# A change to a kernel

A Trainium2 kernel in raw Bass. Each change is traced through the code before it is run; then its result is given, and at the end why.

## The inputs

From the reference program:

~~~python
D_MODEL = 2048
BATCH = 1
SEQ = 256
DEPTH = 1
GRID_W = 64
CTX_LEN = 256
D_FF = 5632
N_MOD = 9
EPS = 1e-6
HG_WIDTH = D_MODEL // 2
HG_HEADS = 8
HG_DK = HG_WIDTH // HG_HEADS
HG_DV = HG_WIDTH // HG_HEADS
CHUNK = 64
HY_WIDTH = D_MODEL - HG_WIDTH
FILT_EMB = 33
FILT_ORDER = 64
DECAY_TARGET = 1e-2
DECAY_FAST_PCT = 0.3
DECAY_SLOW_PCT = 1.5
COL_Q = 3 * HG_WIDTH
COL_G = 4 * HG_WIDTH
COL_HY = 5 * HG_WIDTH
IN_COLS = 5 * HG_WIDTH + 3 * HY_WIDTH
kernel_name = 'hybrid_hgrn2_hyena_macaron_dit'
F32 = jnp.float32
_drawn_inputs = setup_inputs
def setup_inputs(seed: int = 0) -> dict:
    key = jax.random.key(seed)
    ks = iter(jax.random.split(key, 40))
    def nrm(shape, scale):
        return jax.random.normal(next(ks), shape, F32) * scale
    def gain(shape):
        return 1.0 + nrm(shape, 0.02)
    return {
        'x': nrm((BATCH, SEQ, D_MODEL), 1.0),
        'c': nrm((BATCH, D_MODEL), 1.0),
        'ctx': nrm((BATCH, CTX_LEN, D_MODEL), 1.0),
        'c_ctx': nrm((D_MODEL,), 1.0),
        'ada_w': nrm((DEPTH, D_MODEL, N_MOD * D_MODEL), D_MODEL ** -0.5),
        'ada_b': nrm((DEPTH, N_MOD * D_MODEL), 0.02),
        'norm_ffn1': gain((DEPTH, D_MODEL)),
        'ffn1_w1': nrm((DEPTH, D_MODEL, D_FF), D_MODEL ** -0.5),
        'ffn1_w3': nrm((DEPTH, D_MODEL, D_FF), D_MODEL ** -0.5),
        'ffn1_w2': nrm((DEPTH, D_FF, D_MODEL), D_FF ** -0.5),
        'norm_mix': gain((DEPTH, D_MODEL)),
        'w_in': nrm((DEPTH, D_MODEL, IN_COLS), D_MODEL ** -0.5),
        'hg_lb_logits': nrm((2, DEPTH + 1, HG_WIDTH), 0.5),
        'hg_norm': gain((DEPTH, HG_WIDTH)),
        'hy_conv_w': nrm((DEPTH, 3, 3 * HY_WIDTH), 3 ** -0.5),
        'hy_conv_b': nrm((DEPTH, 3 * HY_WIDTH), 0.02),
        'filt_w1': nrm((DEPTH, FILT_EMB, FILT_ORDER), FILT_EMB ** -0.5),
        'filt_b1': nrm((DEPTH, FILT_ORDER), 0.1),
        'filt_w2': nrm((DEPTH, FILT_ORDER, FILT_ORDER), FILT_ORDER ** -0.5),
        'filt_b2': nrm((DEPTH, FILT_ORDER), 0.1),
        'filt_w3': nrm((DEPTH, FILT_ORDER, FILT_ORDER), FILT_ORDER ** -0.5),
        'filt_b3': nrm((DEPTH, FILT_ORDER), 0.1),
        'filt_freq': 1.0 + nrm((DEPTH, FILT_ORDER), 0.1),
        'filt_w_out': nrm((DEPTH, FILT_ORDER, 4 * HY_WIDTH), FILT_ORDER ** -0.5),
        'hy_d': nrm((DEPTH, 2, HY_WIDTH), 0.1),
        'w_out': nrm((DEPTH, D_MODEL, D_MODEL), D_MODEL ** -0.5),
        'norm_ffn2': gain((DEPTH, D_MODEL)),
        'ffn2_w1': nrm((DEPTH, D_MODEL, D_FF), D_MODEL ** -0.5),
        'ffn2_w3': nrm((DEPTH, D_MODEL, D_FF), D_MODEL ** -0.5),
        'ffn2_w2': nrm((DEPTH, D_FF, D_MODEL), D_FF ** -0.5),
        'final_norm': gain((D_MODEL,)),
    }
def setup_inputs(seed=0):
    import zlib
    import numpy as np
    out = dict(_drawn_inputs(seed))
    spreads = {}
    factors = {'ctx': 3.244,
     'norm_ffn1': 5.679,
     'norm_mix': 4.281,
     'hg_norm': 22.471,
     'hy_conv_b': 64.0,
     'filt_b1': 4.866,
     'filt_b2': 3.637,
     'filt_b3': 4.102,
     'filt_freq': 8.0,
     'norm_ffn2': 22.208,
     'final_norm': 7.88}
    for name, (base, spread) in spreads.items():
        noise = np.random.default_rng([zlib.crc32(name.encode()), seed]).standard_normal(out[name].shape)
        drawn = base * np.exp(spread * noise) if base else spread * noise
        out[name] = __import__('jax').numpy.asarray(drawn.astype(out[name].dtype))
    for name, factor in factors.items():
        out[name] = (out[name] * factor).astype(out[name].dtype)
    return out
~~~

## The kernel

This version passes the check below. Parts that the changes do not touch are left out, as marked.

~~~python
from contextlib import ExitStack
import numpy as np
import concourse.bass as bass
from concourse import mybir
F32 = mybir.dt.float32
F32R = mybir.dt.float32r
I32 = mybir.dt.int32
ACT = mybir.ActivationFunctionType
ALU = mybir.AluOpType
P = 128
D = 2048
KB = D // P
SEQ = 256
CTX = 256
# ... lines 15 to 21 left out
HEADS = 8
PAIRS = HEADS // 2
# ... lines 24 to 29 left out
LEVELS = 8
# ... lines 31 to 36 left out
U_HG = U_CTX + 12 * PAIRS
U_HY = U_HG + 20 * PAIRS
U_OUT = U_HY + 12 * PAIRS
# ... lines 40 to 53 left out
def shape_tables():
# ... lines 55 to 58 left out
    def blocks(m):
        return m.reshape(TB, P, m.shape[1]).transpose(1, 0, 2).reshape(P, -1)
# ... lines 61 to 75 left out
    deltas = np.abs(np.linspace(np.log(1e-2) / 1.5, np.log(1e-2) / 0.3, HY, dtype=np.float32))
    window = blocks(np.exp(-tt[:, None] * deltas)).astype(np.float32)
# ... lines 78 to 89 left out
    def __init__(self, base, it=0, per=0):
        self.base, self.it, self.per = base, it, per
# ... lines 92 to 98 left out
def build(nc, i, out):
    with ExitStack() as life:
        def sem(name):
            return life.enter_context(nc.semaphore(name))
        def sb(name, shape, dt=F32, scope=life):
            return scope.enter_context(nc.sbuf_tensor(name, shape, dt))
# ... lines 105 to 126 left out
        hg_cols = sb("hg_cols", [P, PAIRS, 10])
        hy_cols = sb("hy_cols", [P, PAIRS, 24])
        states = sb("states", [P, PAIRS, 4, DK])
# ... lines 130 to 168 left out
        h1_hi = sb("h1_hi", [P, 2, KB, SEQ], F32R, scope=ffn)
# ... lines 170 to 177 left out
        ck = sb("ck", [P, 2, 2, CTX], scope=con)
# ... lines 179 to 182 left out
        cexp = sb("cexp", [P, 2, 2, CTX], scope=con)
        ckd = sb("ckd", [P, 2, 2, CTX], scope=con)
# ... lines 185 to 192 left out
        mask = sb("mask", [P, 7, P], I32, scope=hgs)
# ... lines 194 to 196 left out
        xa = sb("xa", [P, 2, 2, SEQ], scope=hgs)
        xe = sb("xe", [P, 2, 2, SEQ], scope=hgs)
# ... lines 199 to 278 left out
        STATS, SPLIT = ("sq", "sum", "mean", "root", "rstd"), ("xn", "hi", "lo")
# ... lines 280 to 287 left out
        cs = chain_sems("ctx", ("cur", "gate", "log", "v", "k", "init", "sum", "sumb", "exp", "kd", "tpe", "tok", "st", "stout"))
        xs = chain_sems("hg", ("cur", "gate", "log", "v", "k", "init", "sum", "exp", "kq", "score", "pred",
                               "tpe", "tok", "ope", "osq", "mean", "root", "rstd", "on", "mix"))
        ys = chain_sems("hy", ("cur", "spec", "tab", "cb", "conv", "tpe", "ut", "specfree", "fft", "prod", "yf", "inv", "z"))
        msk_in = sem("msk_in")
        ms = chain_sems("wout", ("hi", "lo", "res"))
        fin = chain_sems("fin", ("o", "tr", "ev", "dma"))
        def load_unit(sy, un, j, src):
# ... lines 296 to 298 left out
            a = src.shape[1]
# ... lines 300 to 327 left out
        def square_block(ac, s, src, kb):
            if kb >= 2:
                ac.wait_ge(s["sum"], kb - 1)
# ... lines 331 to 333 left out
        def sum_block(ve, s, kb, ntok):
            ve.wait_ge(s["sq"], kb + 1)
            if kb == 0:
                nc.vector.tensor_copy(sq_sum[:, 0:ntok], sq[0][:, 0:ntok]).then_inc(s["sum"], 1)
            else:
                ve.wait_ge(s["sum"], kb)
                nc.vector.tensor_tensor(sq_sum[:, 0:ntok], sq_sum[:, 0:ntok], sq[kb % 2][:, 0:ntok],
                                        ALU.add).then_inc(s["sum"], 1)
# ... lines 342 to 348 left out
        def norm_pe(pe, s, ntok):
            pe.wait_ge(s["sum"], KB)
            nc.tensor.matmul(bank[7][:, 0:ntok], ones_d[:], sq_sum[:, 0:ntok], start=True, stop=True).then_inc(s["mean"], 1)
        def modulate_dve(ve, s, which, src, lo, tcs, r0=0, halves_done=1):
            shift = (0, 3, 6)[which]
            ve.wait_ge(s["rstd"], halves_done)
            def scaled(kb):
                if kb >= 2:
                    ve.wait_ge(s["lo"], kb - 1)
                for t, part in enumerate(src):
                    ins = nc.vector.scalar_tensor_tensor(
                        out=xn[kb % 2][:, t * 256:(t + 1) * 256], in0=part[:, kb, :],
                        scalar=scale_a[:, which, kb, tcs[t]:tcs[t] + 1], in1=rstd[:, r0 + t * 256:r0 + (t + 1) * 256],
                        op0=ALU.mult, op1=ALU.mult)
                ins.then_inc(s["xn"], 1)
            scaled(0)
            for kb in range(KB):
# ... lines 366 to 368 left out
                for t in range(len(src)):
                    ins = nc.vector.scalar_tensor_tensor(
                        out=lo(t, kb), in0=xn[kb % 2][:, t * 256:(t + 1) * 256],
                        scalar=mods[:, shift, kb, tcs[t]:tcs[t] + 1], in1=s["hi_ap"](t, kb).bitcast(F32),
                        op0=ALU.add, op1=ALU.subtract)
# ... lines 374 to 387 left out
        def ffn_loops(eng, base, body, loops):
            start = 0
            for count, ada in loops:
                with eng.Fori(0, count) as it:
# ... lines 392 to 445 left out
        def ada_step(ve, ada, it, n, m):
# ... lines 447 to 450 left out
            for t, total in enumerate(ada_tiles(ada, n)):
                done = (ada_x, ada_c)[t]
                if m == 0:
                    nc.vector.tensor_scalar(total, src, silu_c[:, m, t:t + 1], None, ALU.mult).then_inc(done, 1)
                else:
                    ve.wait_ge(done, ada_done(ada, it, n, m))
                    nc.vector.scalar_tensor_tensor(out=total, in0=src, scalar=silu_c[:, m, t:t + 1],
                                                   in1=total, op0=ALU.mult, op1=ALU.add).then_inc(done, 1)
        def wide_landed(eng, m, it):
            eng.wait_ge(wide_in[m % WIDE], (it * (ADA_BODY // WIDE) + (m // WIDE + 1)) * 16)
        def ew_before(m):
            return sum(n % KB not in ADA_PE for n in range(m))
# ... lines 463 to 476 left out
        def ada_vector(ve, src, sums, kb, x_done):
            if kb == 0:
                nc.vector.tensor_scalar(sums[0], src, silu_c[:, kb, 0:1], None, ALU.mult).then_inc(ada_x, 1)
            else:
                ve.wait_ge(ada_x, x_done)
                nc.vector.scalar_tensor_tensor(out=sums[0], in0=src, scalar=silu_c[:, kb, 0:1],
                                               in1=sums[0], op0=ALU.mult, op1=ALU.add).then_inc(ada_x, 1)
        def ada_scalar(ac, src, sums, kb, prod, added):
            if kb:
                ac.wait_ge(ada_add, added)
            nc.scalar.activation(prod if kb else sums[1], src, ACT.Copy, scale=silu_c[:, kb, 1:2]).then_inc(ada_c, 1)
        def ada_gpsimd(po, sums, prod, c_done, added):
            po.wait_ge(ada_c, c_done)
            po.wait_ge(ada_add, added)
            nc.gpsimd.tensor_tensor(sums[1], sums[1], prod, ALU.add).then_inc(ada_add, 1)
        def ada_total(pe, sums, to, streams, fresh):
            for b in range(HALF // P):
                for t in range(streams):
                    ins = nc.tensor.matmul(bank[to][:, 2 * b + t:2 * b + t + 1], sums[t][:, b * P:(b + 1) * P],
# ... lines 496 to 552 left out
        def ffn_act(ac, s, base, g, g_hi, ntok, loops, norm, res):
# ... lines 554 to 563 left out
            def step(un, j, at, c):
                round_unit(ac, un, j + AHEAD)
                if j in (at[0], at[2]):
                    silu(un, j, at.index(j) // 2, c)
                if j in (at[1], at[3]):
                    ghi(at.index(j) // 2, c)
# ... lines 570 to 585 left out
        def ffn_dve(ve, s, base, g, g_hi, g_lo, ntok, res, gt, loops, norm):
            ve.sem_inc(s["bfree"], KB)
            downs = DOWN[ntok]
            def gmul(un, j, sub, c):
                ve.wait_ge(w_used, used(un, j))
                for b in range(2):
                    n = 2 * sub + b
                    ve.wait_ge(s["silu"], c * FBLK + (n + 1))
                    nc.vector.tensor_tensor(g[n], g[n], up_bank(2 + b, ntok), ALU.mult).then_inc(s["gmul"], 1)
# ... lines 595 to 598 left out
            def add(un, j, jj, c, norm=None):
                if jj == 0:
                    ve.wait_ge(s["bfree"], c * KB + KB)
                for q in range(2):
# ... lines 603 to 607 left out
                    for t, part in enumerate(res):
                        ins = nc.vector.scalar_tensor_tensor(
                            out=part[:, d, :], in0=bank[downs[d % len(downs)]][:, t * 256:(t + 1) * 256],
                            scalar=gate[:, gt, d, t:t + 1], in1=part[:, d, :], op0=ALU.mult, op1=ALU.add)
# ... lines 612 to 614 left out
            def step(un, j, at, c):
                if j in (at[1], at[3]):
                    gmul(un, j, at.index(j) // 2, c)
                    glo(at.index(j) // 2, c)
# ... lines 619 to 622 left out
            def body(un, c, ada, it):
                for j in range(24):
# ... lines 625 to 627 left out
                    if 4 <= j < 12:
                        add(un, j, j - 4, c)
# ... lines 630 to 634 left out
            for j in range(8):
                if un.number(j + AHEAD) < U_END:
                    rest_unit(ve, un, j + AHEAD)
                add(un, j, j, N_CHUNK - 1, norm)
            sum_block(ve, norm, KB - 1, ntok)
        def as_rows(ap, n):
            return ap.rearrange("(n p) -> n p", p=P) if len(ap.shape) == 1 else ap
# ... lines 642 to 659 left out
        def _(sy):
            for tile, r, n, src in ROWS:
                sy.dma_start(rows[tile][r:r + n, :], as_rows(src, n)).then_inc(small_in, 16)
            sy.dma_start(ident[:], i["t_ident"]).then_inc(small_in, 16)
            sy.dma_start(emb[:], i["t_emb"]).then_inc(small_in, 16)
            sy.dma_start(fw1[:], i["filt_w1"][0]).then_inc(small_in, 16)
            sy.dma_start(fw23[:, 0, :], i["filt_w2"][0]).then_inc(small_in, 16)
            sy.dma_start(fw23[:, 1, :], i["filt_w3"][0]).then_inc(small_in, 16)
            for n, name in enumerate(("filt_b1", "filt_b2", "filt_b3", "filt_freq")):
                sy.dma_start(fbias[:, n:n + 1], i[name][0].rearrange("(p a) -> p a", a=1)).then_inc(small_in, 16)
            sy.dma_start(dft[:], i["t_dft"]).then_inc(tab_in, 16)
            sy.dma_start(window[:].rearrange("p a c -> p (a c)"), i["t_window"]).then_inc(tab_in, 16)
            sy.dma_start(xin[:], i["x"][0].rearrange("(a p) d -> p a d", p=P)).then_inc(x_in, 16)
            sy.dma_start(yin[:], i["ctx"][0].rearrange("(a p) d -> p a d", p=P)).then_inc(y_in, 16)
            with sy.Fori(0, 2) as filt:
                for half in range(2):
                    for o in range(24):
                        if o == 0:
                            sy.wait_ge(fs_taps_pe, filt * 8 + (half * 4 + 4))
                            for r in range(2):
                                sy.dma_start(fout[:, r, :],
                                             i["filt_w_out"][0][:, bass.ds(filt * (2 * HY) + (r * HY + half * 512), 512)]
                                             ).then_inc(fs_in, 16)
                        if o == 12:
                            sy.wait_ge(fs_norm, filt * 2 + (half + 1))
                            sy.dma_start(hyd_row[:], i["hy_d"][0][bass.ds(filt, 1), half * 512:(half + 1) * 512]
                                         ).then_inc(fs_hyd, 16)
                        load_wide(sy, 24 * half + o, filt)
            ffn_sync(sy, U_FFN1, i["ffn1_w1"][0], i["ffn1_w3"][0], i["ffn1_w2"][0], F1_LOOPS)
            with sy.Fori(0, PAIRS) as it:
                un = Units(U_CTX, it, 12)
                for j in range(12):
                    load_unit(sy, un, j, col_src(w_in, j % 4, it * 256 + CTX_COLS[j // 4]))
            with sy.Fori(0, PAIRS) as it:
                un = Units(U_HG, it, 20)
                for j in range(20):
                    load_unit(sy, un, j, col_src(w_in, j % 4, it * 256 + HG_COLS[j // 4]))
            with sy.Fori(0, PAIRS) as it:
                un = Units(U_HY, it, 12)
                for j in range(12):
                    load_unit(sy, un, j, col_src(w_in, j % 4, it * 256 + HY_COLS[j // 4]))
            with sy.Fori(0, KB // 4) as it:
                un = Units(U_OUT, it, 8)
                for j in range(8):
                    load_unit(sy, un, j, col_src(i["w_out"][0], j % 4, it * 512 + j // 4 * 256))
            ffn_sync(sy, U_FFN2, i["ffn2_w1"][0], i["ffn2_w3"][0], i["ffn2_w2"][0], F2_LOOPS)
            for q in range(4):
                sy.wait_ge(fin["ev"], 2 * (q + 1))
# ... lines 708 to 713 stand in the diff
            if lv:
                eng.wait_ge(done, it * 16 + 2 * lv)
            total = (cg if lv == 0 else ctot[(lv - 1) % 2])[:, d].rearrange("p h t -> p (h t)")
            pair = total[:, 0:2 * SEQ >> lv].rearrange("p (n s) -> p n s", s=2)
            part = halves(csum[:, d], 1 << lv)[:, :, d, :]
            ops.tensor_tensor(part, part, pair[:, :, 1 - d:2 - d].to_broadcast(list(part.shape)), ALU.add).then_inc(done, 1)
            nxt = ctot[lv % 2][:, d].rearrange("p h t -> p (h t)")[:, 0:SEQ >> lv]
            ops.tensor_tensor(nxt, pair[:, :, 0], pair[:, :, 1], ALU.add).then_inc(done, 1)
        @block.gpsimd
        def _(po):
            nc.gpsimd.memset(ones_d[:], 1.0 / D).then_inc(memsets, 1)
            nc.gpsimd.memset(ones_h[:], 1.0 / DK).then_inc(memsets, 1)
            nc.gpsimd.memset(ones_1[:], 1.0).then_inc(memsets, 1)
            po.sem_inc(ada_add, 3)
            with po.Fori(0, 2) as filt:
                for m in range(ADA_BODY):
                    if m % KB and m % KB not in ADA_PE:
# ... lines 731 to 764 stand in the diff
                po.wait_ge(ys["specfree"], it + 1)
                for f in range(2):
                    po.dma_start(spec[:, f, :, :, :].rearrange("p a b c -> p (a b) c"),
                                 spec_dram[f][:, :, bass.ds(it * 256, 256)]).then_inc(ys["spec"], 16)
        SMALL = 16 * (len(ROWS) + 9)
        SUMS_AT = (6, 7, 6)
        SPEC_BANKS = (0, 1, 2, 3, 5)
        SPECTRA_AT = (16, 17, 18, 20, 21)
        @block.tensor
        def _(pe):
            pe.sem_inc(w_used, RING)
            pe.sem_inc(ada_used, WIDE)
            pe.sem_inc(ada_pe, 1)
            pe.sem_inc(fs_taps_pe, 4)
            pe.sem_inc(fs_spec, 5)
            pe.wait_ge(small_in, SMALL)
            for n in range(3):
                nc.tensor.transpose(bank[n][:, 0:N_COLS[n]], rows[n][0:N_COLS[n], :],
                                    ident[0:N_COLS[n], 0:N_COLS[n]]).then_inc(rows_t, 1)
            pe.wait_ge(cols_done, 3)
            def layer(n):
                if n:
                    pe.wait_ge(fm_sin, n)
                nc.tensor.matmul(bank[4][0:FILT_ORDER, 0:SEQ], fw1[:] if n == 0 else fw23[:, n - 1, :],
                                 emb[:] if n == 0 else hid[n - 1][:], start=True, stop=True).then_inc(fm_pe, 1)
            layer(0)
            for g in range(16):
                if g == 6:
                    layer(1)
                if g == 12:
                    layer(2)
                src = xin if g < 8 else yin
                pe.wait_ge(x_in if g < 8 else y_in, 16)
                if g >= 4:
                    pe.wait_ge(tr_out, g - 3)
                for k in range(2):
                    for a in range(TB):
                        kb = 2 * (g % 8) + k
                        ins = nc.tensor.transpose(bank[g % 4][:, k * 256 + a * P:k * 256 + (a + 1) * P],
                                                  src[:, a, kb * P:(kb + 1) * P], ident[:])
                ins.then_inc(tr_done, 1)
            pe.wait_ge(memsets, 3)
            norm_pe(pe, n1, 512)
            pe.wait_ge(silu_done, 1)
            pe.wait_ge(fm_sin, 3)
            pe.wait_ge(tab_in, 32)
            pe.wait_ge(n1["root"], 1)
            with pe.Fori(0, 2) as filt:
                for half in range(2):
# ... lines 814 to 847 left out
                    for o in range(24):
# ... lines 849 to 857 left out
                        if o in SPECTRA_AT:
                            spectra(SPECTRA_AT.index(o))
# ... lines 860 to 868 left out
            with pe.Fori(0, PAIRS) as it:
                un = Units(U_CTX, it, 12)
                def to_tokens(n):
                    if n < 2:
                        pe.wait_ge(cs["kd"], it * 2 + (n + 1))
                    else:
                        pe.wait_ge(cs["v"], it + 2)
                    for h in range(2):
                        for a in range(TB):
                            src = cv[:, h, a * P:(a + 1) * P] if n == 2 else ckd[:, n, h, a * P:(a + 1) * P]
                            ins = nc.tensor.transpose(bank[3 + n][:, (2 * h + a) * P:(2 * h + a + 1) * P], src, ident[:])
                    ins.then_inc(cs["tpe"], 1)
                for j in range(12):
                    if j < 4:
                        pe.wait_ge(nctx["lo"], 4 * (j + 1))
                    if j == 8:
                        pe.wait_ge(cs["stout"], it + 1)
# ... lines 886 to 891 left out
                pe.wait_ge(cs["tok"], it * 3 + 3)
# ... lines 893 to 898 left out
                ins.then_inc(cs["st"], 1)
            pe.wait_ge(nx["lo"], KB + 2)
            with pe.Fori(0, PAIRS) as it:
                un = Units(U_HG, it, 20)
                def score(s):
                    pe.wait_ge(xs["kq"], it * 10 + (s + 1))
                    pe.wait_ge(xs["pred"], it * 9 + (s - 1) + 2)
                    for h in range(2):
                        for a in range(TB):
                            b = a if s < LEVELS else 1 - a
# ... lines 909 to 926 left out
                score(LEVELS)
# ... lines 928 to 930 left out
                for n in range(4):
# ... lines 932 to 935 left out
                    for h in range(2):
                        for a in range(TB):
                            at = 2 * h + a
                            other = 2 * h + 1 - a
                            left, right = ((vtok[:, at, :], prob[:, at, :]),
                                           (s_cur[:, h, :], lq[1][:, h, a * P:(a + 1) * P]),
                                           (s_cur[:, 2 + h, :], lk[1][:, h, a * P:(a + 1) * P]),
                                           (vtok[:, other, :], cross[:, other, :]))[n]
# ... lines 944 to 949 left out
            with pe.Fori(0, PAIRS) as it:
# ... lines 951 to 988 left out
            with pe.Fori(0, KB // 4) as it:
# ... lines 990 to 997 left out
            pe.wait_ge(n2["sum"], 1 + KB // 2)
# ... lines 999 to 1013 left out
        def _(ac):
            ac.sem_inc(cs["stout"], 1)
            ac.sem_inc(cs["v"], 1)
# ... lines 1017 to 1036 left out
            with ac.Fori(0, 2) as filt:
# ... lines 1038 to 1070 left out
                nc.scalar.activation(k_ap, bank[b][:], ACT.Sigmoid, scale=-1.0)
                nc.scalar.activation(g_ap, bank[b][:], ACT.Sigmoid).then_inc(s["gate"], 1)
            def keys_logs(s, it, d, k_ap, g_ap, cur):
                ac.wait_ge(s["gate"], it * 2 + (d + 1))
                ac.wait_ge(s["cur"], it + 1)
                for h in range(2):
                    ins = nc.scalar.activation(g_ap[:, h * 256:(h + 1) * 256], g_ap[:, h * 256:(h + 1) * 256], ACT.Ln,
                                               scale=cur[:, 4 + 2 * d + h:5 + 2 * d + h], bias=cur[:, 2 * d + h:2 * d + h + 1])
                ins.then_inc(s["log"], 1)
                for h in range(2):
                    ins = nc.scalar.activation(k_ap[:, h * 256:(h + 1) * 256], k_ap[:, h * 256:(h + 1) * 256], ACT.Copy,
                                               scale=cur[:, 4 + 2 * d + h:5 + 2 * d + h])
                ins.then_inc(s["k"], 1)
            def flat(ap):
                return ap.rearrange("p h t -> p (h t)")
            with ac.Fori(0, PAIRS) as it:
                un = Units(U_CTX, it, 12)
                def decay(d):
                    ac.wait_ge(cs["sumb" if d else "sum"], it * 16 + 16)
                    nc.scalar.activation(cexp[:, d], csum[:, d], ACT.Exp).then_inc(cs["exp"], 1)
                def tokens(n):
                    ac.wait_ge(cs["tpe"], it * 3 + (n + 1))
                    nc.scalar.activation(flat(ctok[:, n]), bank[3 + n][:], ACT.Copy).then_inc(cs["tok"], 1)
                for j in range(12):
                    round_unit(ac, un, j + AHEAD)
                    if j in (4, 6, 8, 10):
                        k = (j - 4) // 2
                        ac.wait_ge(nx["xn"], it * 4 + (k + 1))
                        nc.scalar.activation(hx_hi[:, bass.ds(it * 4 + k, 1), :].rearrange("p a c -> p (a c)"),
                                             xn[k % 2][:, 0:256], ACT.Identity, bias=column(mods[:, 3], it * 4 + k, 0)
                                             ).then_inc(nx["hi"], 1)
                    if j in (3, 7):
                        d = j // 4
                        gates(cs, d, d, flat(ck[:, d]), flat(cg[:, d]), used(un, j))
                    if j in (4, 8):
                        d = j // 4 - 1
                        keys_logs(cs, it, d, flat(ck[:, d]), flat(cg[:, d]), c_cur)
                    if j == 9:
                        decay(0)
                    if j == 10:
                        decay(1)
                    if j == 11:
                        tokens(0)
                ac.wait_ge(w_used, used(un, 11))
                nc.scalar.activation(flat(cv[:]), bank[2][:], ACT.Copy).then_inc(cs["v"], 1)
                tokens(1)
                tokens(2)
# ... lines 1118 to 1124 stand in the diff
                    s = lv + 1
                    if lv == 0:
                        ac.wait_ge(xs["log"], it * 2 + 2)
                        ac.wait_ge(xs["init"], it + 1)
                    if lv >= 2:
                        ac.wait_ge(xs["kq"], it * 10 + (s - 1))
                    for d in range(2):
                        if lv:
                            ac.wait_ge(xs["sum"], it * 32 + (4 * lv + 2 * d - 2))
                        if lv < LEVELS:
                            m = 1 << lv
                            nc.scalar.activation(halves(eq[s % 2][:], m)[:, :, 1 - d, :], halves(xa[:, d], m)[:, :, 1 - d, :], ACT.Exp)
                            nc.scalar.activation(halves(ek[s % 2][:], m)[:, :, d, :], halves(xe[:, d], m)[:, :, d, :], ACT.Exp
                                                 ).then_inc(xs["exp"], 1)
                        else:
                            nc.scalar.activation((ek if d else eq)[1][:], xa[:, d], ACT.Exp).then_inc(xs["exp"], 1)
                for j in range(20):
                    round_unit(ac, un, j + AHEAD)
                    if j in (3, 7):
                        d = j // 4
                        gates(xs, d, d, flat(xk[:, d]), flat(xa[:, d]), used(un, j))
                    if j in (4, 8):
                        d = j // 4 - 1
                        keys_logs(xs, it, d, flat(xk[:, d]), flat(xa[:, d]), x_cur)
                    if j == 11:
                        ac.wait_ge(w_used, used(un, j))
                        nc.scalar.activation(flat(xq[:]), bank[2][:], ACT.Copy, scale=DK ** -0.5).then_inc(xs["v"], 1)
                    if j == 15:
                        ac.wait_ge(w_used, used(un, j))
                        nc.scalar.activation(flat(xv[:]), bank[3][:], ACT.Copy).then_inc(xs["v"], 1)
                    if j in EXP_AT:
                        decays(EXP_AT.index(j))
                    if j == 18:
                        ac.wait_ge(xs["tpe"], it + 1)
                        nc.scalar.activation(flat(vtok[:]), bank[7][:], ACT.Copy).then_inc(xs["tok"], 1)
                ac.wait_ge(w_used, used(un, 19))
                nc.scalar.activation(flat(xg[:]), bank[4][:], ACT.Silu).then_inc(xs["v"], 1)
                ac.wait_ge(xs["ope"], it + 1)
                nc.scalar.activation(osq[:], bank[2][:], ACT.Square).then_inc(xs["osq"], 1)
                ac.wait_ge(xs["mean"], it + 1)
                nc.scalar.activation(root[:], bank[7][:], ACT.Sqrt, bias=EPS).then_inc(xs["root"], 1)
            with ac.Fori(0, PAIRS) as it:
                un = Units(U_HY, it, 12)
                for j in range(12):
                    round_unit(ac, un, j + AHEAD)
                    if j % 4 == 3:
                        ac.wait_ge(w_used, used(un, j))
# ... lines 1172 to 1181 left out
            ac.wait_ge(ys["z"], 2 + 2 * PAIRS)
            for n in range(4):
                nc.scalar.activation(m_hi[:, 4 * n:4 * n + 4, :], mix[:, 4 * n:4 * n + 4, :], ACT.Copy).then_inc(ms["hi"], 1)
            with ac.Fori(0, KB // 4) as it:
                un = Units(U_OUT, it, 8)
                for j in range(8):
                    round_unit(ac, un, j + AHEAD)
                    if j % 4 == 3:
                        b = j // 4
                        ac.wait_ge(ms["res"], it * 2 + (b + 3))
                        ac.wait_ge(n2["sum"], it * 2 + (b + 1))
# ... lines 1193 to 1203 left out
        def _(ve):
# ... lines 1205 to 1224 left out
            nc.vector.tensor_tensor(lbt[:], lbe[:, 0], lbe[:, 1], ALU.add).then_inc(lb_dve, 1)
# ... lines 1226 to 1228 left out
            nc.vector.tensor_tensor(lb[:], lbe[:, 0], lbt[:], ALU.mult).then_inc(lb_dve, 1)
            ve.wait_ge(lb_dve, 6)
            for d in range(2):
                by_pair = lb[:, d, :].rearrange("p (a h) -> p a h", h=2)
                nc.vector.tensor_copy(hg_cols[:, :, 2 * d:2 * d + 2], by_pair)
                nc.vector.tensor_scalar(hg_cols[:, :, 4 + 2 * d:6 + 2 * d], by_pair, -1.0, 1.0, ALU.mult, ALU.add)
# ... lines 1235 to 1247 left out
            for n in range(3):
                ve.wait_ge(fm_pe, n + 1)
                r, a, k = ang[n % 2], ang[2], ang[3]
                nc.vector.tensor_scalar(a[:], bank[4][0:FILT_ORDER, 0:SEQ], fbias[:, n:n + 1], fbias[:, 3:4],
                                        ALU.add, ALU.mult).then_inc(fm_dve, 1)
                ve.wait_ge(fm_dve, 6 * n + 1)
                nc.vector.tensor_scalar(k[:], a[:], 1.0 / TWO_PI, MAGIC, ALU.mult, ALU.add).then_inc(fm_dve, 1)
# ... lines 1255 to 1257 left out
                for m, (c, src) in enumerate(((C1, a), (C2, r))):
                    nc.vector.scalar_tensor_tensor(out=r[:], in0=k[:], scalar=-c, in1=src[:], op0=ALU.mult, op1=ALU.add
                                                   ).then_inc(fm_dve, 1)
                    ve.wait_ge(fm_dve, 6 * n + 4 + m)
                nc.vector.scalar_tensor_tensor(out=a[:], in0=k[:], scalar=-C3, in1=r[:], op0=ALU.mult, op1=ALU.add
# ... lines 1263 to 1269 left out
            with ve.Fori(0, 2) as filt:
                for half in range(2):
                    def window_taps():
                        for n in range(4):
                            ve.wait_ge(fs_taps_pe, filt * 8 + (half * 4 + n + 5))
                            nc.vector.tensor_tensor(taps[:, n // 2, n % 2, :], bank[n][:],
                                                    window[:, n // 2, half * 512:(half + 1) * 512], ALU.mult).then_inc(fs_taps, 1)
                        ve.wait_ge(fs_taps, filt * 8 + (half * 4 + 8))
                        nc.vector.memset(taps[0:1, 0, 1, :], 0.0).then_inc(fs_tz, 1)
                    def even_odd():
                        ve.wait_ge(fs_tz, filt * 2 + (half + 1))
                        ve.wait_ge(fs_spec, filt * 10 + (half * 5 + 5))
                        nc.vector.tensor_tensor(tsum[:], taps[:, :, 0, :], taps[:, :, 1, :], ALU.add)
# ... lines 1283 to 1286 left out
                    def scale(a):
                        if a == 0:
                            ve.wait_ge(fs_inv, filt * 8 + (half * 4 + 2))
                        nc.vector.tensor_tensor(tsum[:, a, :], tsum[:, a, :], l1inv[:], ALU.mult)
                        nc.vector.tensor_tensor(tdif[:, a, :], tdif[:, a, :], l1inv[:], ALU.mult).then_inc(fs_inv, 1)
                    def direct():
                        ve.wait_ge(fs_inv, filt * 8 + (half * 4 + 4))
                        ve.wait_ge(fs_hyd, filt * 32 + (half * 16 + 16))
                        nc.vector.tensor_tensor(tsum[0:1, 0, :], tsum[0:1, 0, :], hyd_row[:], ALU.add).then_inc(fs_norm, 1)
# ... lines 1296 to 1317 left out
            def finish_mods(m0, m1, both):
                for t in range(2):
                    for m in range(m0, m1 if t == 0 else both):
                        bias = cols[0][:, m * KB:(m + 1) * KB] if m < 8 else cols[1][:, 0:KB]
                        ins = nc.vector.tensor_tensor(mods[:, m, :, t], mods[:, m, :, t], bias, ALU.add)
                ins.then_inc(mod_done, 1)
            def norm_scale(which, m, streams):
                g = C_GAIN[which]
                for t in range(streams):
                    nc.vector.scalar_tensor_tensor(out=scale_a[:, which, :, t], in0=mods[:, m, :, t], scalar=1.0,
                                                   in1=cols[1][:, g:g + KB], op0=ALU.add, op1=ALU.mult)
            ve.wait_ge(ada_out, 1 + ADA_FIRST_H)
            finish_mods(0, ADA_FIRST, ADA_FIRST)
            ve.wait_ge(mod_done, 1)
            norm_scale(0, 1, 2)
            nc.vector.tensor_scalar(gate[:, 0], mods[:, 2], 0.5, None, ALU.mult).then_inc(mod_done, 1)
            for j in range(AHEAD):
                rest_unit(ve, Units(0), j)
            ve.wait_ge(mod_done, 2)
            modulate_dve(ve, n1, 0, [x_res, y_res], lambda t, kb: h1_lo[:, t, kb, :], (0, 1), 0, 2)
            ffn_dve(ve, fa, U_FFN1, g1, g1_hi, g1_lo, 512, [x_res, y_res], 0, F1_LOOPS, nctx)
            ve.wait_ge(ada_out, 1 + 2 * N_MOD)
            finish_mods(ADA_FIRST, N_MOD, 5)
            ve.wait_ge(mod_done, 3)
            norm_scale(1, 4, 2)
            norm_scale(2, 7, 1)
            nc.vector.tensor_copy(gate_x[:], mods[:, 5, :, 0])
            nc.vector.tensor_scalar(gate[:, 2, :, 0], mods[:, 8, :, 0], 0.5, None, ALU.mult).then_inc(mod_done, 1)
            rstd_dve(ve, nctx, (1, 0))
            ve.wait_ge(mod_done, 4)
            modulate_dve(ve, nctx, 1, [y_res], lambda t, kb: hc_lo[:, kb, :], (1,), 256)
            with ve.Fori(0, PAIRS) as it:
                un = Units(U_CTX, it, 12)
                ve.wait_ge(cs["v"], it + 1)
                nc.vector.tensor_copy(c_cur[:], hg_cols[:, bass.ds(it, 1), :].rearrange("p a c -> p (a c)")).then_inc(cs["cur"], 1)
                for j in range(12):
                    rest_unit(ve, un, j + AHEAD)
                    if j in (3, 5, 7, 9):
                        k = (j - 3) // 2
                        ve.wait_ge(nctx["rstd"], 2)
                        ve.wait_ge(nctx["lo"], KB)
                        ve.wait_ge(nx["lo"], it * 4 + (k + 1))
                        nc.vector.scalar_tensor_tensor(
                            out=xn[k % 2][:, 0:256], in0=x_res[:, bass.ds(it * 4 + k, 1), :].rearrange("p a c -> p (a c)"),
                            scalar=column(scale_a[:, 1], it * 4 + k, 0), in1=rstd[:, 0:256], op0=ALU.mult, op1=ALU.mult
                            ).then_inc(nx["xn"], 1)
                    if j in (4, 6, 8, 10):
                        k = (j - 4) // 2
                        ve.wait_ge(nx["hi"], it * 4 + (k + 1))
                        nc.vector.scalar_tensor_tensor(
                            out=hx_lo[:, bass.ds(it * 4 + k, 1), :].rearrange("p a c -> p (a c)"), in0=xn[k % 2][:, 0:256],
# ... lines 1369 to 1379 stand in the diff
                        ve.wait_ge(cs["init"], it + 1)
            ve.wait_ge(cs["stout"], 1 + PAIRS)
            with ve.Fori(0, PAIRS) as it:
                un = Units(U_HG, it, 20)
                nc.vector.tensor_copy(s_cur[:].rearrange("p n c -> p (n c)"),
                                      states[:, bass.ds(it, 1)].rearrange("p a n c -> p (a n c)"))
                nc.vector.tensor_copy(x_cur[:], hg_cols[:, bass.ds(it, 1), :].rearrange("p a c -> p (a c)")).then_inc(xs["cur"], 1)
                nc.vector.memset(xe[:], 0.0).then_inc(xs["init"], 1)
                def keys(s):
                    b = s % 2
                    if s >= 2:
                        ve.wait_ge(xs["score"], it * 9 + (s - 1))
                    if s == 0:
                        ve.wait_ge(xs["k"], it * 2 + 2)
                        ve.wait_ge(xs["v"], it * 3 + 1)
                        nc.vector.tensor_tensor(lk[b][:], xk[:, 0], xk[:, 1], ALU.add)
                        nc.vector.tensor_copy(lq[b][:], xq[:]).then_inc(xs["kq"], 1)
                        return
                    ve.wait_ge(xs["exp"], it * 18 + 2 * s)
                    nc.vector.tensor_tensor(lq[b][:], xq[:], eq[b][:], ALU.mult)
                    if s <= LEVELS:
                        m = 1 << (s - 1)
                        for side in range(2):
                            ins = nc.vector.tensor_tensor(halves(lk[b][:], m)[:, :, side, :], halves(xk[:, side], m)[:, :, side, :],
                                                          halves(ek[b][:], m)[:, :, side, :], ALU.mult)
                    else:
                        ins = nc.vector.tensor_tensor(lk[b][:], xq[:], ek[b][:], ALU.mult)
                    ins.then_inc(xs["kq"], 1)
                def take(s):
                    ve.wait_ge(xs["score"], it * 9 + (s + 1))
                    scores = bank[5 + s % 2][:].rearrange("p (n c) -> p n c", n=4)
                    if s == 0:
                        nc.vector.tensor_tensor(prob[:], scores, ident[:].rearrange("p (a c) -> p a c", a=1).to_broadcast([P, 4, P]),
                                                ALU.mult).then_inc(xs["pred"], 1)
                    elif s < LEVELS:
                        ve.wait_ge(xs["pred"], it * 9 + (s + 2))
                        ve.wait_ge(msk_in, 16)
                        nc.vector.tensor_copy(spec_mark[:], ident[:, 0:1])
                        nc.vector.copy_predicated(prob[:], mask[:, s - 1:s, :].to_broadcast([P, 4, P]), scores
# ... lines 1419 to 1425 stand in the diff
                    if j >= 13:
                        take(j - 13)
                keys(LEVELS + 1)
                take(LEVELS - 1)
                take(LEVELS)
                ve.wait_ge(xs["root"], it + 1)
                nc.vector.reciprocal(rstd[:], root[:]).then_inc(xs["rstd"], 1)
                ve.wait_ge(xs["rstd"], it + 1)
                for h in range(2):
                    ins = nc.vector.scalar_tensor_tensor(out=onorm[:, h, :], in0=bank[2][:, h * 256:(h + 1) * 256],
                                                         scalar=x_cur[:, 8 + h:9 + h], in1=rstd[:, h * 256:(h + 1) * 256],
                                                         op0=ALU.mult, op1=ALU.mult)
                ins.then_inc(xs["on"], 1)
                ve.wait_ge(xs["on"], it + 1)
                ve.wait_ge(xs["v"], it * 3 + 3)
                nc.vector.tensor_tensor(mix[:, bass.ds(it * 2, 2), :], onorm[:], xg[:], ALU.mult).then_inc(xs["mix"], 1)
            with ve.Fori(0, PAIRS) as it:
                un = Units(U_HY, it, 12)
                nc.vector.tensor_copy(y_cur[:], hy_cols[:, bass.ds(it, 1), :].rearrange("p a c -> p (a c)")).then_inc(ys["cur"], 1)
                def products(f):
                    if f == 0:
                        ve.wait_ge(ys["spec"], it * 32 + 32)
                    ve.wait_ge(ys["fft"], it * 2 + (f + 1))
                    re, im = (bank[4 + n][:].rearrange("p (b c) -> p b c", b=2) for n in range(2))
                    for n, (part, s) in enumerate(((re, 0), (im, 1), (re, 1), (im, 2))):
                        ins = nc.vector.tensor_tensor(prod[n][:], part, spec[:, f, s], ALU.mult)
                        if n % 2:
                            ins.then_inc(ys["prod"], 1)
                    for n in range(2):
                        ve.wait_ge(ys["prod"], it * 4 + (2 * f + n + 1))
                        nc.vector.tensor_tensor(yf[:, n], prod[2 * n][:], prod[2 * n + 1][:],
                                                ALU.add if n else ALU.subtract).then_inc(ys["yf"], 1)
                def gated(f):
                    ve.wait_ge(ys["inv"], it * 2 + (f + 1))
                    ve.wait_ge(ys["conv"], it * 12 + (12 if f else 8))
                    y = bank[6][:].rearrange("p (b c) -> p b c", b=2)
                    dst = mix[:, bass.ds(it * 2 + HEADS, 2), :] if f else zg[:]
                    nc.vector.tensor_tensor(dst, y, conv[:, 1 + f], ALU.mult).then_inc(ys["z"], 1)
                for j in range(12):
                    rest_unit(ve, un, j + AHEAD)
                    if j in (6, 11):
                        products(j // 11)
                    if j == 8:
                        gated(0)
                    if j % 4 == 3:
                        p = j // 4
                        ve.wait_ge(ys["cb"], it * 3 + (p + 1))
                        for b in range(2):
# ... lines 1474 to 1476 left out
                            nc.vector.scalar_tensor_tensor(out=o[:, :, 1:], in0=u[:, :, :-1], scalar=y_cur[:, c0:c0 + 1],
                                                           in1=o[:, :, 1:], op0=ALU.mult, op1=ALU.add).then_inc(ys["conv"], 1)
                            ve.wait_ge(ys["conv"], it * 12 + (4 * p + 2 * b + 1))
                            nc.vector.scalar_tensor_tensor(out=o[:, :, :-1], in0=u[:, :, 1:], scalar=y_cur[:, c0 + 2:c0 + 3],
                                                           in1=o[:, :, :-1], op0=ALU.mult, op1=ALU.add).then_inc(ys["conv"], 1)
# ... lines 1482 to 1488 left out
            nc.vector.memset(sq_sum[:], 0.0).then_inc(n2["sum"], 1)
            with ve.Fori(0, KB // 4) as it:
                un = Units(U_OUT, it, 8)
                def squares(b):
                    ve.wait_ge(n2["sq"], it * 2 + (b + 1))
                    ve.wait_ge(n2["sum"], it * 2 + (b + 1))
                    nc.vector.tensor_tensor(sq_sum[:], sq_sum[:], sq[b], ALU.add).then_inc(n2["sum"], 1)
                for j in range(8):
# ... lines 1497 to 1499 left out
                    if j % 4 == 3:
                        ve.wait_ge(w_used, used(un, j))
                        for b in range(2):
                            d = it * 4 + (j // 4 * 2 + b)
                            res = x_res[:, bass.ds(d, 1), :].rearrange("p a c -> p (a c)")
                            ins = nc.vector.scalar_tensor_tensor(
                                out=res, in0=bank[j // 4][:, b * 256:(b + 1) * 256],
                                scalar=gate_x[:, bass.ds(d, 1)], in1=res, op0=ALU.mult, op1=ALU.add)
# ... lines 1508 to 1514 left out
            for kb in range(KB):
                nc.vector.scalar_tensor_tensor(out=xo[:, kb, :], in0=x_res[:, kb, :], scalar=cols[1][:, 64 + kb:65 + kb],
                                               in1=rstd[:, 0:256], op0=ALU.mult, op1=ALU.mult).then_inc(fin["o"], 1)
# ... lines 1518 to 1521 left out
def kernel(**inputs):
# ... lines 1523 to 1526 left out
    for name, a in [(n, inputs[n]) for n in _INS] + list(shape_tables().items()):
        a = np.ascontiguousarray(a)
        arrays[f"in_{name}_dram"] = a
        args[name] = nc.dram_tensor(f"in_{name}_dram", a.shape, mybir.dt.from_np(a.dtype), kind="ExternalInput").ap()
# ... lines 1531 to 1534 left out
~~~

## The check

Each version is built for the chip and then run in the instruction-level simulator with its race detector on. The run must end, and the outputs must be finite and agree with the reference within bounds. A version can fail by a data race, a semaphore race, a deadlock, NaN or inf, wrong values, a read of memory that it has not written, or a refusal by the build. The simulator fills memory that was never written with NaN and refuses most reads of bytes that still belong to an earlier tile. The race detector takes semaphore waits and drains, with what follows from them, as order. Queue order serves between TensorE's matmuls and transposes, except in the row-tile case below; on another engine it does not order a compute instruction's write after an earlier compute instruction's read, whatever the distance. It also counts as data races, when nothing orders them, two engines on one PSUM bank and 32-partition quadrant, reads included; two matmuls from different row tiles of one tiling mode into one bank and quadrant; and two Pool instructions in which different Q7 cores both read or both write the same 16 partitions, the cores being counted from each operand's start partition. A wait on an engine's compute instruction covers its earlier compute instructions. Most reads of SBUF or PSUM bytes last written under another tensor's name are refused, padding included.

## Change 1, to the kernel above

~~~diff
--- before.py
+++ after.py
@@ -708,6 +708,7 @@
                 sy.dma_start(out[0][:, q * 512:(q + 1) * 512].rearrange("(a p) d -> p a d", p=P),
                              xt[:, :, q * 512:(q + 1) * 512]).then_inc(fin["dma"], 16)
             sy.wait_ge(fin["dma"], 16 * 4)
+        EXP_AT = (8, 10, 12, 13, 14, 15, 16, 17, 18)
         def halves(ap, m):
             return ap.rearrange("p h (n s m) -> p (h n) s m", s=2, m=m)
         def ctx_level(eng, ops, d, lv, done, it):
@@ -731,34 +732,8 @@
                         n = ew_before(m) - (m // KB + 1)
                         ada_gpsimd(po, ada_sum[m // KB], ada_prod[n % 3], filt * (3 * ADA_EW) + (WIDE + ew_before(m) + 1),
                                    filt * (3 * (ADA_EW - 1)) + (3 + n))
-            with po.Fori(0, PAIRS) as it:
-                po.wait_ge(cs["init"], it + 1)
-                po.wait_ge(cs["log"], it * 2 + 1)
-                for lv in range(LEVELS):
-                    ctx_level(po, nc.gpsimd, 0, lv, cs["sum"], it)
-                for d in range(2):
-                    po.wait_ge(cs["exp"], it * 2 + (d + 1))
-                    po.wait_ge(cs["k"], it * 2 + (d + 1))
-                    nc.gpsimd.tensor_tensor(ckd[:, d], ck[:, d], cexp[:, d], ALU.mult).then_inc(cs["kd"], 1)
+            po.wait_ge(cs["exp"], 2 * PAIRS)
             po.dma_start(mask[:].rearrange("p a c -> p (a c)"), i["t_mask"]).then_inc(msk_in, 16)
-            with po.Fori(0, PAIRS) as it:
-                po.wait_ge(xs["init"], it + 1)
-                po.wait_ge(xs["log"], it * 2 + 2)
-                for lv in range(LEVELS):
-                    m = 1 << lv
-                    shape = [P, SEQ // m, m]
-                    for d in range(2):
-                        upto, behind = halves(xa[:, d], m), halves(xe[:, d], m)
-                        tot = upto[:, :, d, m - 1:m] if d == 0 else upto[:, :, 1, 0:1]
-                        other = upto[:, :, 1, m - 1:m] if d == 0 else upto[:, :, 0, 0:1]
-                        po.wait_ge(xs["exp"], it * 18 + (2 * lv + d + 1))
-                        if lv:
-                            po.wait_ge(xs["sum"], it * 32 + (4 * lv + 2 * d - 2))
-                        nc.gpsimd.tensor_tensor(behind[:, :, d, :], behind[:, :, d, :], other.to_broadcast(shape),
-                                                ALU.add).then_inc(xs["sum"], 1)
-                        po.wait_ge(xs["sum"], it * 32 + (4 * lv + 2 * d + 1))
-                        nc.gpsimd.tensor_tensor(upto[:, :, 1 - d, :], upto[:, :, 1 - d, :], tot.to_broadcast(shape),
-                                                ALU.add).then_inc(xs["sum"], 1)
             po.wait_ge(xs["mix"], 1 + PAIRS)
             po.dma_start(dfty[:], i["t_dft"]).then_inc(ys["tab"], 16)
             with po.Fori(0, PAIRS) as it:
@@ -1118,7 +1093,6 @@
                 ac.wait_ge(cs["st"], it + 1)
                 nc.scalar.activation(states[:, bass.ds(it, 1)].rearrange("p a n c -> p (a n c)"), bank[6][:], ACT.Copy
                                      ).then_inc(cs["stout"], 1)
-            EXP_AT = (8, 10, 12, 13, 14, 15, 16, 17, 18)
             with ac.Fori(0, PAIRS) as it:
                 un = Units(U_HG, it, 20)
                 def decays(lv):
@@ -1369,11 +1343,21 @@
                             scalar=column(mods[:, 3], it * 4 + k, 0),
                             in1=hx_hi[:, bass.ds(it * 4 + k, 1), :].rearrange("p a c -> p (a c)").bitcast(F32),
                             op0=ALU.add, op1=ALU.subtract).then_inc(nx["lo"], 1)
+                    if j in (5, 6):
+                        if j == 5:
+                            ve.wait_ge(cs["log"], it * 2 + 1)
+                        for lv in range(4 * (j - 5), 4 * (j - 4)):
+                            ctx_level(ve, nc.vector, 0, lv, cs["sum"], it)
                     if j in (8, 9):
                         if j == 8:
                             ve.wait_ge(cs["log"], it * 2 + 2)
                         for lv in range(4 * (j - 8), 4 * (j - 7)):
                             ctx_level(ve, nc.vector, 1, lv, cs["sumb"], it)
+                    if j in (10, 11):
+                        d = j - 10
+                        ve.wait_ge(cs["exp"], it * 2 + (d + 1))
+                        ve.wait_ge(cs["k"], it * 2 + (d + 1))
+                        nc.vector.tensor_tensor(ckd[:, d], ck[:, d], cexp[:, d], ALU.mult).then_inc(cs["kd"], 1)
                     if j == 2:
                         ve.wait_ge(cs["stout"], it + 1)
                         nc.vector.memset(csum[:], 0.0).then_inc(cs["init"], 1)
@@ -1419,7 +1403,24 @@
                                                   ).then_inc(xs["pred"], 1)
                     else:
                         nc.vector.tensor_copy(cross[:], scores).then_inc(xs["pred"], 1)
+                def sums(lv):
+                    m = 1 << lv
+                    shape = [P, SEQ // m, m]
+                    for d in range(2):
+                        upto, behind = halves(xa[:, d], m), halves(xe[:, d], m)
+                        tot = upto[:, :, d, m - 1:m] if d == 0 else upto[:, :, 1, 0:1]
+                        other = upto[:, :, 1, m - 1:m] if d == 0 else upto[:, :, 0, 0:1]
+                        ve.wait_ge(xs["exp"], it * 18 + (2 * lv + d + 1))
+                        if lv:
+                            ve.wait_ge(xs["sum"], it * 32 + (4 * lv + 2 * d - 2))
+                        nc.vector.tensor_tensor(behind[:, :, d, :], behind[:, :, d, :], other.to_broadcast(shape),
+                                                ALU.add).then_inc(xs["sum"], 1)
+                        ve.wait_ge(xs["sum"], it * 32 + (4 * lv + 2 * d + 1))
+                        nc.vector.tensor_tensor(upto[:, :, 1 - d, :], upto[:, :, 1 - d, :], tot.to_broadcast(shape),
+                                                ALU.add).then_inc(xs["sum"], 1)
                 for j in range(20):
+                    if j - 1 in EXP_AT[:LEVELS]:
+                        sums(EXP_AT.index(j - 1))
                     if j >= 11:
                         keys(j - 11)
                     rest_unit(ve, un, j + AHEAD)
~~~

### Trace

1. The hunks, in order.
   - H1: `EXP_AT` moves from the ScalarE body to the enclosing `build` scope.
   - H2 (Pool): the context loop goes (level sums for d=0 on `csum`, `cg`, `ctot`; `ckd` products; `cs["sum"]`, `cs["kd"]`). The HG sums go (`xa`, `xe`, `xs["sum"]`). `po.wait_ge(cs["exp"], 2 * PAIRS)` now precedes the `mask` DMA.
   - H3 (ScalarE): the old `EXP_AT` line goes.
   - H4 (VectorE, context loop): `ctx_level(ve, nc.vector, 0, ...)` at j=5,6; `ckd` products at j=10,11.
   - H5 (VectorE, HG loop): `sums(lv)` at j=9,11,13..18, before `keys`.

2. H1/H3: `EXP_AT` is bound before the engine bodies run, with the same nine values, so both closures find it. `EXP_AT[:LEVELS]` is 8,10,12..17, and `index(j - 1)` gives lv 0..7. All eight levels are issued, each once.

3. H2, waits removed with the Pool loop: `init`, `log`, `exp`, `k`, and Pool's own on `sum`. Can the `mask` DMA now start earlier than before? The last old waits were `exp` 8 and `k` 8 at it=3. The new wait is `exp` 8, the increment of ScalarE's `decay(1)` at it=3. ScalarE did `keys_logs` (`k` 8) and `decay(0)` (after `cs["sum"]` 64) earlier, and `decay(1)` waits `cs["sumb"]` 64. A wait on a compute instruction covers that engine's earlier compute instructions and what the engine had waited for, so `init`, `log`, `k` and both sums are covered.

   Scopes `con` and `hgs` may share bytes; the layout lines are left out. Could `mask` land on `ck`, `cexp` or `ckd`, still used by the it=3 product on VectorE? In the old code nothing waited for the last Pool product (`kd` 7, 8) or the PE transposes of `ckd` before the DMA, and queue order does not order a DMA write after a Pool read. Such an overlap would have been a race already in the version stated to pass. Products of it=0..2 are behind `exp` 8 through ScalarE's `tokens`, which wait `tpe`, which follows `kd`. The set ordered before the DMA has not shrunk on the printed lines.

4. H4, level sums. At it=0, j=2: memset of `csum`, then `ve.wait_ge(cs["init"], it + 1)`. At j=5 VectorE waits `cs["log"]` 1, from ScalarE j=4, which needs `xn` from VectorE j=3. Levels 0..3 run, then 4..7 at j=6. Level 1 waits `sum` 2, level 4 waits 8, level 7 waits 14; the total is 16, matching `decay(0)`'s `it * 16 + 16`. At it=3 the base is 48 and the end 64.
   Within a level, is `ctot` overwritten while read? Level 2 writes `ctot[0]`, last read by level 1; the wait for 4 covers both of its operations. Across iterations, level 0 writes `ctot[0]`, read by the previous level 7: `log` at it+1 follows ScalarE's earlier `decay(0)`, which waited for all 16. The d=1 levels use other bytes (`[:, d]`) and `sumb`. `sum` and `sumb` are each incremented only by VectorE's compute instructions, so no count can be met two ways.

5. H4, products. j=10 waits `exp` it*2+1 and `k` it*2+1; j=11 waits +2. `ckd`, `ck`, `cexp` are full 128-partition SBUF tensors, legal for VectorE and in one start quadrant.
   Deadlock? `decay(0)` is in ScalarE j=9 and needs VectorE j=6; `decay(1)` in j=10 needs VectorE j=9 (`sumb`). ScalarE j=10 also needs `xn` k=3 from VectorE j=9. VectorE j=10 waits on `hi` k=3 from ScalarE j=10, whose waits are satisfied by then. At j=11 ScalarE does `round_unit` before `tokens(0)`, so VectorE's `rest_unit` there is not held behind `tpe`.
   PE's `to_tokens` calls fall in left-out lines. `to_tokens(2)` needs `cv`, copied after unit 11, so it cannot precede that unit. For `to_tokens(0)` and `(1)` a ring dependence cannot be excluded in full: `kd` now comes after `rest_unit` 10+AHEAD and 11+AHEAD.
   Overwrite of `ckd` at it+1: `exp` of it+1 follows `tokens` of it, which waited `tpe`. Overwrite of `ck` by the next `gates` follows `tokens(1)`, hence `kd` 2. Closed.

6. H5, ordering inside `sums`. lv=0, d=0: waits `exp` 1. That ScalarE increment follows its waits on `log` 2 and `init` 1, so the VectorE memset of `xe` and the logs in `xa` are complete although the explicit waits are gone. `behind` increments `sum` to 1; the wait for 1 precedes the write of `upto[:, :, 1 - d]`, whose edge `behind` read. d=1 gives 3 and 4.
   lv=4, d=1 waits `exp` 10 and `sum` 16, the end of level 3's d=1 pair (4*3+4). lv=7, d=1 waits 28 and ends at 32; `decays(8)` asks for 30 and 32. At it=3 the bases are 96 and 54.
   The next memset of `xe` follows `keys(9)`'s wait on `exp` it*18+18, behind `sum` 32. Next `gates` writes of `xa` are behind `decays(8)`. Closed.

7. H5, does VectorE wait on something that waits on VectorE later? `sums` at j needs ScalarE's `decays` of j-1.
   - j=9: `decays(0)` at ScalarE j=8, free of later work.
   - j=11: `decays(1)` at j=10, wants `sum` 2,4 from j=9.
   - j=13: `decays(2)` at j=12, wants `kq` 2, from `keys(1)` at VectorE j=12.
   - j=16: `decays(5)` at j=15, wants `kq` 5, from `keys(4)` at j=15. ScalarE j=15 also first waits PE's unit 15.
   - j=18: `decays(7)` at j=17, wants `kq` 7, from `keys(6)` at j=17.
   - `decays(8)` at ScalarE j=18 wants `kq` 8, from `keys(7)` at VectorE j=18, after `sums(7)`.
   Always an earlier trip. `keys(8)` at j=19 needs `exp` 16, from `decays(7)`; `keys(9)` follows `decays(8)`.

8. The unit-15 wait is a tight point: PE would deadlock if it asked for `score(5)` (needs `keys(5)`, VectorE j=16) before finishing unit 15. The placement of `score` is left out. `take(s)` runs at j=13+s and `score(LEVELS)` stands after the loop, which is consistent with `score(s)` near trip 12+s, so `score(5)` near 17; this is not proved.

9. Operands: `xa` and `xe` views are [P, 256/m, m] with partitions in dim 0; broadcasts of [P, 256/m, 1] are the same shapes for VectorE, all in SBUF. `tensor_tensor` reads its two inputs on its own ports, and in-place output equals the first input exactly. The Trainium skill's rule for two SBUF inputs in different quadrants does not bite: all start at partition 0.

10. Later Pool work: `po.wait_ge(xs["mix"], 1 + PAIRS)` before `dfty` covers all VectorE sums, which precede `mix` on that engine; ScalarE and PE reach it through `on` and `v`. Closed.

11. Weighing: no fault follows from the printed lines. The riskiest new access is VectorE's in-place update of `xa`/`xe` against ScalarE's `Exp` reads, closed by `ve.wait_ge(xs["exp"], it * 18 + (2 * lv + d + 1))`. What remains is a cycle through unseen PE placements or an unseen overlap of `mask`. The forecast is a pass.

Verdict before the run: it passes the check (chance of passing: 84 in 100).

### Result

The version passed the check. It also gave the right result on a Trainium2 chip.

## Why change 1 passed

A near version failed with a data race:

~~~text
RaceCondition: Single-core race (core 0)
WRITE(h1_hi) without proper synchronization with prior op WRITE(mask) that updates msk_in to 16, but this WRITE only waited on msk_in >= 0. The prior op is SDMA packets on SWDGE queue 0 (qPoolDynamic) engines 0,1,2,3,4,5,6,7,8,9,10,11,12,13,14,15 (#0 on engine 0).
Prior Instruction I-2477 :  PL DMACopy out=[dt.int32@mask_set:[[896, 128], [1, 896]]] in=[dt.int32@in_t_mask_dram_set:[[896, 128], [1, 896]]] queue=qPoolDynamic mode=Copy oob_is_err=True cce_op=AluOpType.bypass single_packet=False ant_dge_precooked=False  update:S[msk_in]+=16
[cut]
~~~

From that version to this one:

~~~diff
--- before.py
+++ after.py
@@ -733,4 +733,5 @@
                         ada_gpsimd(po, ada_sum[m // KB], ada_prod[n % 3], filt * (3 * ADA_EW) + (WIDE + ew_before(m) + 1),
                                    filt * (3 * (ADA_EW - 1)) + (3 + n))
+            po.wait_ge(cs["exp"], 2 * PAIRS)
             po.dma_start(mask[:].rearrange("p a c -> p (a c)"), i["t_mask"]).then_inc(msk_in, 16)
             po.wait_ge(xs["mix"], 1 + PAIRS)
~~~

The easiest place to break was the `mask` DMA. Its destination is allocated with `scope=hgs`, while `h1_hi` has `scope=ffn`. The near version's message reports `WRITE(h1_hi) without proper synchronization with prior op WRITE(mask)`, so the two share bytes.

Before the change, the Pool context loop waited on `cs["init"]`, `cs["log"]`, `cs["exp"]` and `cs["k"]`, which kept Pool from reaching the DMA early. Those waits left with the work. The near version has no wait between the Pool ada loop and the DMA, so I-2477 could be issued while FFN1 had yet to write `h1_hi` (likely that write; the message cuts off its instruction).

The one differing line, `po.wait_ge(cs["exp"], 2 * PAIRS)`, restores the order. The count 8 comes from `decay(1)` of the last context iteration, after `cs["sumb"]` reaches 64. The VectorE body runs FFN1 before that loop, so the DMA now follows it. The deciding rule is the check's: semaphore waits, with what follows from them, count as order.

The moved HG sums drop Pool's waits on `xs["init"]` and `xs["log"]`, which ScalarE's first `xs["exp"]` increment of the iteration already follows, and keep the others, such as `ve.wait_ge(xs["exp"], it * 18 + (2 * lv + d + 1))`, and the `ckd` products keep theirs on `cs["exp"]` and `cs["k"]`.

The trace in hindsight. The forecast was right. Step 3 decided it: `exp` 8 covers every wait that left with the Pool loop. It tested `mask` only against `ck`, `cexp` and `ckd`; the overlap that bites without the wait is with `h1_hi`, which it did not name. Step 11 then ranked `xa`/`xe` as the riskiest access.

Step 9 is false in "reads its two inputs on its own ports": the Trainium skill's SBUF page says the second SBUF input comes through the read interface shared with GpSimd. That costs time, not correctness.

Steps 5 and 8 rested on left-out PE placements; step 8's "near 17" was a guess. The pass settles that no deadlock arises there and that no `mask` overlap is reported as a race; it does not show where `score(5)` stands.

To carry over. When work is moved off an engine that later issues a DMA, list the waits that leave with it and check that the DMA is still held until earlier users of its destination bytes are done, including tensors of other allocation scopes.
